# SSD mixer in the odd layer: how the intra-chunk decay matrix is formed from the cumulative sums, and the tiles that feed it

A Trainium2 kernel in Tile, reviewed for correctness before it was run.

## The reference

~~~python
import math
import jax, jax.numpy as jnp
from jax import lax
import numpy as np
D_MODEL = 1024
BATCH = 1
SEQ = 512
DEPTH = 2
N_EVEN = (DEPTH + 1) // 2
N_ODD = DEPTH // 2
EPS = 1e-6
MLA_HEADS = 16
QK_NOPE = 64
QK_ROPE = 32
V_DIM = 64
Q_LORA = 384
KV_LORA = 256
MLA_W = MLA_HEADS * V_DIM
ROPE_THETA = 10000.0
Q_BLOCK = 128
CONV_W = 1024
CONV_K = 31
SSD_HEAD_DIM = 64
SSD_HEADS = 24
SSD_W = SSD_HEADS * SSD_HEAD_DIM
SSD_GROUPS = 4
SSD_HPG = SSD_HEADS // SSD_GROUPS
SSD_STATE = 128
SSD_CONV_K = 5
SSD_CHUNK = 128
XBC_W = SSD_W + 2 * SSD_GROUPS * SSD_STATE
SC_W = 512
SC_K = 3
E_IN = Q_LORA + KV_LORA + QK_ROPE + MLA_W + 3 * CONV_W
O_IN = SSD_W + XBC_W + 2 * SSD_HEADS + 4 * SC_W
kernel_name = "hybrid_mla_conformer_ssd_shortconv_encoder"
def _offsets(*widths):
    out, acc = [], 0
    for w in widths[:-1]:
        acc += w
        out.append(acc)
    return out
def rms_norm(x, g):
    xf = x.astype(jnp.float32)
    y = xf * lax.rsqrt(jnp.mean(xf * xf, axis=-1, keepdims=True) + EPS)
    return (y * g.astype(jnp.float32)).astype(x.dtype)
def layer_norm(x, g, b):
    xf = x.astype(jnp.float32)
    xc = xf - jnp.mean(xf, axis=-1, keepdims=True)
    var = jnp.mean(xc * xc, axis=-1, keepdims=True)
    return (xc * lax.rsqrt(var + EPS) * g.astype(jnp.float32) + b.astype(jnp.float32)).astype(x.dtype)
def dw_conv(u, w):
    k = w.shape[0]
    return lax.conv_general_dilated(
        u, w[:, None, :].astype(u.dtype), window_strides=(1,), padding=[(k // 2, k // 2)],
        dimension_numbers=("NWC", "WIO", "NWC"), feature_group_count=u.shape[-1])
def rope_tables(seq):
    half = QK_ROPE // 2
    inv = ROPE_THETA ** (-jnp.arange(half, dtype=jnp.float32) / half)
    ang = jnp.arange(seq, dtype=jnp.float32)[:, None] * inv[None, :]
    return jnp.cos(ang), jnp.sin(ang)
def apply_rope(x, cos, sin):
    x1, x2 = jnp.split(x, 2, axis=-1)
    cos = cos.astype(x.dtype)
    sin = sin.astype(x.dtype)
    return jnp.concatenate([x1 * cos - x2 * sin, x2 * cos + x1 * sin], axis=-1)
def mla(q_c, kv_c, k_r, w_uq, q_g, w_ukv, kv_g, cos, sin):
    b, s, _ = q_c.shape
    q = (rms_norm(q_c, q_g) @ w_uq).reshape(b, s, MLA_HEADS, QK_NOPE + QK_ROPE)
    q_nope = q[..., :QK_NOPE]
    q_rope = apply_rope(q[..., QK_NOPE:], cos[None, :, None, :], sin[None, :, None, :])
    kv = (rms_norm(kv_c, kv_g) @ w_ukv).reshape(b, s, MLA_HEADS, QK_NOPE + V_DIM)
    k_nope, v = kv[..., :QK_NOPE], kv[..., QK_NOPE:]
    k_rope = apply_rope(k_r, cos[None], sin[None])
    scale = (QK_NOPE + QK_ROPE) ** -0.5
    nb = s // Q_BLOCK
    def to_blocks(t):
        return jnp.moveaxis(t.reshape(b, nb, Q_BLOCK, *t.shape[2:]), 1, 0)
    def attend(blk):
        qn, qr = blk
        sc = jnp.einsum("bqhd,bkhd->bhqk", qn, k_nope) + jnp.einsum("bqhr,bkr->bhqk", qr, k_rope)
        p = jax.nn.softmax(sc.astype(jnp.float32) * scale, axis=-1).astype(v.dtype)
        return jnp.einsum("bhqk,bkhv->bqhv", p, v)
    o = lax.map(attend, (to_blocks(q_nope), to_blocks(q_rope)))
    return jnp.moveaxis(o, 0, 1).reshape(b, s, MLA_W)
def conformer_conv(a, g, w, bias, ln_g, ln_b):
    u = a * jax.nn.sigmoid(g)
    u = dw_conv(u, w) + bias.astype(u.dtype)
    return jax.nn.silu(layer_norm(u, ln_g, ln_b))
def ssd_scan(xs, dt, a, bm, cm):
    b, s, g, r, p = xs.shape
    l = SSD_CHUNK
    c = s // l
    X = (xs * dt[..., None].astype(xs.dtype)).reshape(b, c, l, g, r, p)
    Bc = bm.reshape(b, c, l, g, -1)
    Cc = cm.reshape(b, c, l, g, -1)
    dA = (dt.astype(jnp.float32) * a.astype(jnp.float32)).reshape(b, c, l, g, r)
    a_cs = jnp.cumsum(jnp.moveaxis(dA, 2, -1), axis=-1)
    tri = jnp.tril(jnp.ones((l, l), dtype=bool))
    L = jnp.exp(jnp.where(tri, a_cs[..., :, None] - a_cs[..., None, :], -jnp.inf))
    cb = jnp.einsum("bclgn,bcsgn->bcgls", Cc, Bc)
    M = (cb[:, :, :, None].astype(jnp.float32) * L).astype(X.dtype)
    y_diag = jnp.einsum("bcgrls,bcsgrp->bclgrp", M, X)
    decay_states = jnp.exp(a_cs[..., -1:] - a_cs).astype(X.dtype)
    states = jnp.einsum("bclgn,bcgrl,bclgrp->bcgrpn", Bc, decay_states, X)
    chunk_cs = jnp.cumsum(jnp.pad(a_cs[..., -1], ((0, 0), (1, 0), (0, 0), (0, 0))), axis=1)
    ctri = jnp.tril(jnp.ones((c + 1, c + 1), dtype=bool))[None, :, :, None, None]
    decay_chunk = jnp.exp(jnp.where(ctri, chunk_cs[:, :, None] - chunk_cs[:, None, :], -jnp.inf)).astype(X.dtype)
    states = jnp.pad(states, ((0, 0), (1, 0), (0, 0), (0, 0), (0, 0), (0, 0)))
    entering = jnp.einsum("bzcgr,bcgrpn->bzgrpn", decay_chunk, states)[:, :-1]
    y_off = jnp.einsum("bclgn,bcgrpn,bcgrl->bclgrp", Cc, entering, jnp.exp(a_cs).astype(X.dtype))
    return (y_diag + y_off).reshape(b, s, g, r, p)
def ssd_mixer(z, xbc, dt_f_raw, dt_b_raw, conv_w, conv_b, dt_bias_f, dt_bias_b,
              a_log_f, a_log_b, d_skip, norm_g):
    b, s, _ = xbc.shape
    gn = SSD_GROUPS * SSD_STATE
    xbc = jax.nn.silu(dw_conv(xbc, conv_w) + conv_b.astype(xbc.dtype))
    xs = xbc[..., :SSD_W].reshape(b, s, SSD_GROUPS, SSD_HPG, SSD_HEAD_DIM)
    bm = xbc[..., SSD_W:SSD_W + gn].reshape(b, s, SSD_GROUPS, SSD_STATE)
    cm = xbc[..., SSD_W + gn:].reshape(b, s, SSD_GROUPS, SSD_STATE)
    dt_f = jax.nn.softplus(dt_f_raw + dt_bias_f).reshape(b, s, SSD_GROUPS, SSD_HPG)
    dt_b = jax.nn.softplus(dt_b_raw + dt_bias_b).reshape(b, s, SSD_GROUPS, SSD_HPG)
    a_f = -jnp.exp(a_log_f).reshape(SSD_GROUPS, SSD_HPG)
    a_b = -jnp.exp(a_log_b).reshape(SSD_GROUPS, SSD_HPG)
    flip = lambda t: jnp.flip(t, axis=1)
    y_fwd = ssd_scan(xs, dt_f, a_f, bm, cm)
    y_bwd = flip(ssd_scan(flip(xs), flip(dt_b), a_b, flip(bm), flip(cm)))
    y = y_fwd + y_bwd + d_skip.reshape(SSD_GROUPS, SSD_HPG, 1).astype(xs.dtype) * xs
    y = y.reshape(b, s, SSD_W) * jax.nn.silu(z)
    gw = SSD_W // SSD_GROUPS
    y = rms_norm(y.reshape(b, s, SSD_GROUPS, gw), norm_g.reshape(SSD_GROUPS, gw))
    return y.reshape(b, s, SSD_W)
def short_conv(g_b, g_c, h, w):
    return g_b * dw_conv(g_c * h, w)
def even_layer(x, norm_g, w_in, w_uq, q_g, w_ukv, kv_g, conv_w, conv_b, ln_g, ln_b, w_out, cos, sin):
    u = rms_norm(x, norm_g) @ w_in
    q_c, kv_c, k_r, z_b, glu_a, glu_g, z_a = jnp.split(
        u, _offsets(Q_LORA, KV_LORA, QK_ROPE, MLA_W, CONV_W, CONV_W, CONV_W), axis=-1)
    o_b = mla(q_c, kv_c, k_r, w_uq, q_g, w_ukv, kv_g, cos, sin) * jax.nn.silu(z_b)
    o_a = conformer_conv(glu_a, glu_g, conv_w, conv_b, ln_g, ln_b) * jax.nn.silu(z_a)
    return x + (jnp.concatenate([o_b, o_a], axis=-1) @ w_out).astype(x.dtype)
def odd_layer(x, norm_g, w_in, conv_c_w, conv_c_b, dt_bias_f, dt_bias_b, a_log_f, a_log_b,
              d_skip, ssd_g, conv_d_w, w_out):
    u = rms_norm(x, norm_g) @ w_in
    z_c, xbc, dt_f, dt_b, g_b, g_c, h_d, z_d = jnp.split(
        u, _offsets(SSD_W, XBC_W, SSD_HEADS, SSD_HEADS, SC_W, SC_W, SC_W, SC_W), axis=-1)
    o_c = ssd_mixer(z_c, xbc, dt_f, dt_b, conv_c_w, conv_c_b, dt_bias_f, dt_bias_b,
                    a_log_f, a_log_b, d_skip, ssd_g)
    o_d = short_conv(g_b, g_c, h_d, conv_d_w) * jax.nn.silu(z_d)
    return x + (jnp.concatenate([o_c, o_d], axis=-1) @ w_out).astype(x.dtype)
def setup_inputs(seed: int = 0) -> dict:
    key = jax.random.key(seed)
    ks = iter(jax.random.split(key, 32))
    nrm = lambda shape, scale: jax.random.normal(next(ks), shape, jnp.float32) * scale
    gain = lambda shape: 1.0 + 0.05 * jax.random.normal(next(ks), shape, jnp.float32)
    NE, NO = N_EVEN, N_ODD
    def dt_bias(shape):
        dt = jnp.exp(jax.random.uniform(next(ks), shape, jnp.float32,
                                        minval=math.log(1e-3), maxval=math.log(1e-1)))
        return dt + jnp.log(-jnp.expm1(-dt))
    def a_log(shape):
        return jnp.log(jax.random.uniform(next(ks), shape, jnp.float32, minval=1.0, maxval=16.0))
    return {
        "x": nrm((BATCH, SEQ, D_MODEL), 1.0),
        "norm_e": gain((NE, D_MODEL)),
        "w_in_e": nrm((NE, D_MODEL, E_IN), D_MODEL ** -0.5),
        "w_uq": nrm((NE, Q_LORA, MLA_HEADS * (QK_NOPE + QK_ROPE)), Q_LORA ** -0.5),
        "q_norm": gain((NE, Q_LORA)),
        "w_ukv": nrm((NE, KV_LORA, MLA_HEADS * (QK_NOPE + V_DIM)), KV_LORA ** -0.5),
        "kv_norm": gain((NE, KV_LORA)),
        "conv_a_w": nrm((NE, CONV_K, CONV_W), CONV_K ** -0.5),
        "conv_a_b": nrm((NE, CONV_W), 0.02),
        "ln_a_g": gain((NE, CONV_W)),
        "ln_a_b": nrm((NE, CONV_W), 0.02),
        "w_out_e": nrm((NE, MLA_W + CONV_W, D_MODEL), (MLA_W + CONV_W) ** -0.5),
        "norm_o": gain((NO, D_MODEL)),
        "w_in_o": nrm((NO, D_MODEL, O_IN), D_MODEL ** -0.5),
        "conv_c_w": nrm((NO, SSD_CONV_K, XBC_W), SSD_CONV_K ** -0.5),
        "conv_c_b": nrm((NO, XBC_W), 0.02),
        "dt_bias_f": dt_bias((NO, SSD_HEADS)),
        "dt_bias_b": dt_bias((NO, SSD_HEADS)),
        "a_log_f": a_log((NO, SSD_HEADS)),
        "a_log_b": a_log((NO, SSD_HEADS)),
        "d_skip": gain((NO, SSD_HEADS)),
        "ssd_norm": gain((NO, SSD_W)),
        "conv_d_w": nrm((NO, SC_K, SC_W), SC_K ** -0.5),
        "w_out_o": nrm((NO, SSD_W + SC_W, D_MODEL), (SSD_W + SC_W) ** -0.5),
        "final_norm": gain((D_MODEL,)),
    }
def reference(x, norm_e, w_in_e, w_uq, q_norm, w_ukv, kv_norm, conv_a_w, conv_a_b, ln_a_g, ln_a_b,
              w_out_e, norm_o, w_in_o, conv_c_w, conv_c_b, dt_bias_f, dt_bias_b, a_log_f, a_log_b,
              d_skip, ssd_norm, conv_d_w, w_out_o, final_norm):
    cos, sin = rope_tables(x.shape[1])
    for i in range(DEPTH):
        j = i // 2
        if i % 2 == 0:
            x = even_layer(x, norm_e[j], w_in_e[j], w_uq[j], q_norm[j], w_ukv[j], kv_norm[j],
                           conv_a_w[j], conv_a_b[j], ln_a_g[j], ln_a_b[j], w_out_e[j], cos, sin)
        else:
            x = odd_layer(x, norm_o[j], w_in_o[j], conv_c_w[j], conv_c_b[j], dt_bias_f[j], dt_bias_b[j],
                          a_log_f[j], a_log_b[j], d_skip[j], ssd_norm[j], conv_d_w[j], w_out_o[j])
    return rms_norm(x, final_norm)
_drawn_inputs = setup_inputs
def setup_inputs(seed=0):
    import zlib
    import numpy as np
    out = dict(_drawn_inputs(seed))
    spreads = {}
    factors = {'q_norm': 8.0,
     'kv_norm': 8.0,
     'conv_a_b': 4.955,
     'ln_a_g': 12.315,
     'ln_a_b': 33.08,
     'conv_c_b': 44.442,
     'd_skip': 200.0,
     'norm_o': 2.953,
     'dt_bias_f': 9.47,
     'a_log_f': 14.109,
     'a_log_b': 3.463,
     'ssd_norm': 31.319}
    for name, (base, spread) in spreads.items():
        noise = np.random.default_rng([zlib.crc32(name.encode()), seed]).standard_normal(out[name].shape)
        drawn = base * np.exp(spread * noise) if base else spread * noise
        out[name] = __import__('jax').numpy.asarray(drawn.astype(out[name].dtype))
    for name, factor in factors.items():
        out[name] = (out[name] * factor).astype(out[name].dtype)
    return out
~~~

## The kernel before

This version produced NaN or inf:

~~~text
NonfiniteError: dt.float32@e_5573_set+512:[[1024, 128], [1, 128]]_acted has 7869 nonfinite elements, 48.028564453125%
~~~

Parts that the change does not touch are left out, as marked.

~~~python
from contextlib import ExitStack
import concourse.bass as bass
import concourse.tile as tile
from concourse import mybir
F32 = mybir.dt.float32
F32R = mybir.dt.float32r
I32 = mybir.dt.int32
BF16 = mybir.dt.bfloat16
AF = mybir.ActivationFunctionType
ALU = mybir.AluOpType
AX = mybir.AxisListType
PSUM = bass.MemoryType.PSUM
P = 128
S = 512
NT = 4
D = 1024
KT = 8
EPS = 1e-6
HEADS = 16
QK = 96
NOPE = 64
ROPE = 32
HD = 64
GRP = 4
HPG = 6
GW = 384
SH = 24
PC = {}
# ... lines 29 to 34 left out
NPC = _o
RC = {}
# ... lines 37 to 40 left out
NRC = _o
KC = {}
# ... lines 43 to 46 left out
NKC = _o
def conv_ranges(k):
    r = []
    for j in range(k):
        d = j - k // 2
        if d == 0:
            continue
        lo, hi = max(0, -d), min(S, S - d)
        r.append((j, slice(lo, hi), slice(lo + d, hi + d)))
    return r
EARLY = ("qkv", "a", "g", "uq", "uv", "uk", "zb", "za")
class Weights:
# ... lines 59 to 62 left out
    def _prepare(self):
# ... lines 64 to 67 left out
        raw = self.pool.tile([P, 1152], F32, name="w_raw", tag="w_raw", bufs=self.raw_bufs)[:, :kt * n]
        nc.sync.dma_start(raw, ap)
        hi = self.pool.tile([P, 1152], F32R, name="w_hi", tag="w_hi", bufs=self.bufs)[:, :kt * n]
        lo = self.pool.tile([P, 1152], F32R, name="w_lo", tag="w_lo", bufs=self.bufs)[:, :kt * n]
        nc.scalar.copy(hi, raw)
        eng.tensor_tensor(lo, raw, hi.bitcast(F32), op=ALU.subtract)
        v = lambda t: t.rearrange("p (k n) -> p k n", k=kt)
# ... lines 75 to 83 left out
OUT_E = (list(range(8)), [4, 5, 6, 7, 0, 1, 2, 3])
# ... lines 85 to 92 left out
def weight_slabs(A):
    out = []
    def block(key, ap, n, step):
        for k0 in range(0, ap.shape[1], step):
            k1 = min(k0 + step, ap.shape[1])
            out.append((key, ap[:, k0:k1, :].rearrange("p k n -> p (k n)"), k1 - k0, n))
    for b in range(2):
# ... lines 100 to 133 left out
ODD_TILES = odd_tiles()
def trunk(ctx, tc, A, out, dbg=None):
    nc = tc.nc
    V, G, SC, T = nc.vector, nc.gpsimd, nc.scalar, nc.tensor
    cp = ctx.enter_context(tc.tile_pool(name="const", bufs=1))
    wp = ctx.enter_context(tc.tile_pool(name="wts", bufs=1))
    wd = ctx.enter_context(tc.tile_pool(name="wide", bufs=1))
    dr = ctx.enter_context(tc.tile_pool(name="dr", bufs=1, space=bass.MemoryType.DRAM))
    bg = ctx.enter_context(tc.tile_pool(name="big", bufs=1))
    layer = ExitStack()
    pg = layer.enter_context(tc.tile_pool(name="even", bufs=1, reuse_waits="tile"))
    ps = ctx.enter_context(tc.tile_pool(name="ps", bufs=1, space=PSUM))
    banks = {"acc": 3, "cv": 1, "sb": 2, "tp": 2}
    npage = {"keep": 16, "att": 21, "keys": 4}
    def page(name, tag, dt=F32):
        return pg.tile([P, S], dt, name=name, tag=tag, bufs=npage[tag])
    def wide(name):
        return wd.tile([P, D], F32, name=name, tag="wide", bufs=4)
    def small(shape, name, bufs=2, dt=F32):
        return cp.tile(shape, dt, name=name, tag=name, bufs=bufs)
    def row(name):
        r = cp.tile([P, D], F32, name="gain", tag="gain", bufs=1)
        nc.sync.dma_start(r, A[name])
        return r
    def bank(tag):
        return ps.tile([P, S], F32, name=tag, tag=tag, bufs=banks[tag])
# ... lines 160 to 162 left out
    ne = cp.tile([P, KT], F32, name="ne")
    nc.sync.dma_start(ne, A["ne"])
    warm = cp.tile([P, 1], F32, name="warm")
    V.memset(warm, 0.0)
    SC.activation(warm, warm, AF.Tanh)
    W = Weights(tc, wp, weight_slabs(A), ahead=1, raw_bufs=2, bufs=3)
    kc = cp.tile([P, NKC], F32, name="kc")
    pc = cp.tile([P, NPC], F32, name="pc")
    rc = cp.tile([P, NRC], F32, name="rc")
# ... lines 172 to 195 left out
    def split_psum(hi, lo, src, gain=None):
        if gain is None:
            SC.copy(hi, src)
            V.tensor_tensor(lo, src, hi.bitcast(F32), op=ALU.subtract)
        else:
# ... lines 201 to 222 left out
    def big(name):
        return bg.tile([P, KT, S], F32R, name=name, tag="big", bufs=2)
    def normT(x_tiles, gain, parts, tags):
        hi, lo = big("xT_hi"), big("xT_lo")
        for t in range(NT):
            r, tt = rstd(x_tiles[t], parts[t]), slice(t * P, (t + 1) * P)
            for h in range(2):
                c, hh, kk = page("xn", "keep"), slice(h * S, (h + 1) * S), slice(4 * h, 4 * h + 4)
                V.scalar_tensor_tensor(c, x_tiles[t][:, hh], r, gain[:, hh], op0=ALU.mult, op1=ALU.mult)
                tp = transposed([c[:, k * P:(k + 1) * P] for k in range(4)], tags[t % 2][h])
                split_psum(hi[:, kk, tt], lo[:, kk, tt], tp.rearrange("p (k l) -> p k l", k=4))
# ... lines 234 to 270 left out
    def split_pages(src, new, pair=None):
        hs, ls = [], []
        for n, o in enumerate(src):
            hi, lo = (b[:, n] for b in pair) if pair and n < KT else (new(), new())
            SC.copy(hi, o)
            (V if n % 3 else G).tensor_tensor(lo, o, hi.bitcast(F32), op=ALU.subtract)
            hs.append(hi)
# ... lines 278 to 310 left out
    rd = dr.tile([NT, P], F32, name="rd")
    nc.sync.dma_start(rd.rearrange("t q -> q t"), r4)
    rb = page("rb", "att")
    nc.sync.dma_start(rb, rd.rearrange("(o t) q -> o (t q)", o=1).broadcast_to([P, S]))
    xT = [], []
    xh, xl = big("xT_hi"), big("xT_lo")
    for k in range(KT):
        V.scalar_tensor_tensor(xt[k], xt[k], ne[:, k:k + 1], rb, op0=ALU.mult, op1=ALU.mult)
        SC.copy(xh[:, k], xt[k])
        (V if k % 2 else G).tensor_tensor(xl[:, k], xt[k], xh[:, k].bitcast(F32), op=ALU.subtract)
        xT[0].append(xh[:, k])
        xT[1].append(xl[:, k])
    cos, sin = (kcs(n).rearrange("p (t d) -> p t d", t=4) for n in ("cos", "sin"))
    def rope(dst, src, shape, c, s, name, G=V):
        tmp = pg.tile(shape, F32, name="rope_" + name, tag="rope_" + name, bufs=2)
# ... lines 326 to 331 left out
    kr = pg.tile([P, NT, 96], F32, name="kr")
# ... lines 333 to 355 left out
    cw = pg.tile([P, 8, 31], F32, name="cw")
    G.tensor_scalar(cw.rearrange("p a b -> p (a b)"), pcs("conv_a_w"), 0.5, 0.0, op0=ALU.mult, op1=ALU.add)
    lg = cp.tile([P, 4, 8], F32, name="lg")
# ... lines 359 to 367 left out
    SIDE = (14, 16, 13, 17, 12, 18, 11, 19)
    def conv31(ct, ut):
        c, w = bank("cv"), pg.tile([P, D], F32, name="side", tag="side", bufs=1)
# ... lines 371 to 384 left out
        cs = pg.tile([P, S], F32, name="cs", tag="cs", bufs=1)
        SC.copy(cs, c)
        G.tensor_tensor(ut, cs, side, op=ALU.add)
    QS = float(QK) ** -0.5
    cb = lambda c: c.rearrange("p t (o i d) -> p t o i d", o=1, i=1).broadcast_to([P, NT, 2, 2, ROPE])
    cosb, sinb = cb(cos), cb(sin)
    keys = [[page("k_t", "keys", F32R) for part in range(2)] for j in range(2)]
# ... lines 392 to 394 left out
    QR, KR = (slice(0, 96), slice(64, 192)), (slice(0, 96), slice(0, 128))
    def up_proj():
        q_tm = pg.tile([P, NT, 2, 192], F32, name="q_tm", tag="m6", bufs=2)
        v_tm = pg.tile([P, NT, 256], F32, name="v_tm", tag="v", bufs=2)
# ... lines 399 to 402 left out
        for t, a in mm_tm("uv", cT["kv_norm"], 1, 256, ("acc",) * 4):
            SC.copy(v_tm[:, t], a[:, :256])
        return q_tm, v_tm
    def up_keys():
# ... lines 407 to 427 left out
    sd = dr.tile([8, 2, NT, P], F32, name="sums_d")
    def inverse(p, sums):
# ... lines 430 to 433 left out
        for j in range(2):
            row = sd[p, j].rearrange("(o t) q -> o (t q)", o=1)
            nc.sync.dma_start(inv[j * HD:(j + 1) * HD], row.broadcast_to([HD, S]))
        return inv
    def turn(prs, k):
        pts = []
        for pr in prs:
            tp = transposed([pr[q][:, k * P:(k + 1) * P] for q in range(NT)])
            pt = page("pt", "att")
            (V.tensor_copy if len(pts) else SC.copy)(pt, tp)
            pts.append(pt)
        return pts
# ... lines 446 to 450 left out
                         start=k == 0, stop=k == NT - 1, skip_group_check=True)
        for k in range(NT):
            if k + 2 < NT:
                allp.append(turn(prs, k + 2))
            mms(k)
        return o
    oT = [None] * 16
    u = [glu(), glu()]
    def gate_a(ct):
        z = mm_cm("za", xT)
        oT[8 + ct] = page("oT", "keep")
        gate(oT[8 + ct], z)
    nxt = up_proj()
    up_keys()
    for p in range(8):
        h0 = 2 * (p % 2)
        if h0 == 0:
            q_tm, v_tm = nxt
        sums = small([P, 2, 4], "sums", bufs=2)
        prs = [probs(q_tm, p % 2, j, sums[:, j]) for j in range(2)]
        inv = inverse(p, sums)
        if p < 7:
            up_keys()
        if p < 6:
            u.append(glu())
        else:
            gate_a(2 * p - 12)
            gate_a(2 * p - 11)
        allp = [turn(prs, k) for k in range(2)]
        z = mm_cm("zb", xT)
        if p % 2 == 0:
            pair = wide("oT").rearrange("p (j s) -> p j s", j=2)
        oT[p] = pair[:, p % 2]
        gate(oT[p], z)
        V.tensor_tensor(oT[p], oT[p], inv, op=ALU.mult)
        if p % 2 and p < 7:
            nxt = up_proj()
        o = weigh(prs, allp, v_tm, h0)
        V.tensor_tensor(oT[p], o, oT[p], op=ALU.mult)
    for ct in range(8):
        conv31(ct, u[ct])
    gate_a(4)
    gate_a(5)
    ob = split_pages(oT[:8], lambda: page("o_s", "att", F32R))
    st = [small([P, 2, 6], "bn", bufs=4) for _ in range(NT)]
    for h in range(2):
        for t in range(NT):
            tp = transposed([u[h * 4 + j][:, t * P:(t + 1) * P] for j in range(4)], "tp")
            V.bn_stats(st[t][:, h], tp)
    mv = small([P, NT, 2], "mv", bufs=1)
    rs = small([P, 2, 4], "rs2", bufs=1)
    for t in range(NT):
        V.bn_aggr(mv[:, t], st[t])
    ve = small([P, 4], "ve")
    V.tensor_scalar(ve, mv[:, :, 1], EPS, None, op0=ALU.add)
    rsqrt(rs[:, 0], ve, 4)
    V.tensor_tensor(rs[:, 1], mv[:, :, 0], rs[:, 0], op=ALU.mult)
    ld = dr.tile([2, NT, P], F32, name="ln_d")
    nc.sync.dma_start(ld.rearrange("h t q -> q h t"), rs)
    lb = [page("ln_b", "keys") for _ in range(2)]
    for h in range(2):
        nc.sync.dma_start(lb[h], ld[h].rearrange("(o t) q -> o (t q)", o=1).broadcast_to([P, S]))
    gate_a(6)
    gate_a(7)
    for ct in range(8):
        th, v, y = page("ln_th", "att"), page("ln_v", "att"), u[ct]
        V.tensor_tensor(y, y, lb[0], op=ALU.mult)
        V.tensor_tensor(y, y, lb[1], op=ALU.subtract)
        SC.activation(th, y, AF.Tanh, bias=lg[:, 1, ct:ct + 1], scale=lg[:, 0, ct:ct + 1])
        SC.activation(v, y, AF.Identity, bias=lg[:, 3, ct:ct + 1], scale=lg[:, 2, ct:ct + 1])
        V.scalar_tensor_tensor(v, th, 1.0, v, op0=ALU.add, op1=ALU.mult)
        G.tensor_tensor(oT[8 + ct], oT[8 + ct], v, op=ALU.mult)
    oh, ol = (a + b for a, b in zip(ob, split_pages(oT[8:], None, (big("o_hi"), big("o_lo")))))
    x1 = []
    for t in range(NT):
        x1.append(wide("x1"))
        nc.sync.dma_start(x1[t], A["x"][t * P:(t + 1) * P, :])
    parts = [small([P, 4], "part", bufs=4) for _ in range(NT)]
    for h in range(2):
        c = slice(h * S, (h + 1) * S)
        o = [[p[2 * i + j] for i in OUT_E[h] for j in range(2)] for p in (oh, ol)]
        for t, a in mm_tm("oe", o, 8, 512, four(h), 2 if h else 1):
            V.tensor_tensor(x1[t][:, c], a, x1[t][:, c], op=ALU.add)
            halves_square(parts[t], x1[t], h)
    if dbg == "even":
        for t in range(NT):
            nc.sync.dma_start(out[t * P:(t + 1) * P, :], x1[t])
        layer.close()
        return
    x1d = dr.tile([S, D], F32, name="x1d")
    for t in range(NT):
        nc.sync.dma_start(x1d[t * P:(t + 1) * P, :], x1[t])
    xT = normT(x1, row("norm_o"), parts, (("cv", "acc"), ("acc", "acc")))
    layer.close()
    pg = ctx.enter_context(tc.tile_pool(name="odd", bufs=1, reuse_waits="tile"))
    npage = {"keep": 4}
    def bc(col, n, w):
        return col.rearrange("p (n o) -> p n o", o=1).broadcast_to([P, n, w])
    def over_t(row, n):
        return row.rearrange("p (o n) -> p o n", o=1).broadcast_to([P, NT, n])
    NH = 2 * SH
    def one(shape, name, dt=F32):
        return pg.tile(shape, dt, name=name)
    def tmp(name, tag, bufs, shape=(P, S), dt=F32):
        return pg.tile(list(shape), dt, name=name, tag=tag, bufs=bufs)
    def prow(nm):
        return rc[:, RC[nm][0]:RC[nm][0] + RC[nm][1]]
    zg = [tmp("zg", "zg", GRP, (P, NT, GW)) for _ in range(GRP)]
    dtr = one([P, NT, NH], "dtr")
    taps5, taps3 = conv_ranges(5), conv_ranges(3)
    def conv5(key, i, c):
        z = mm_cm(key, xT)
        w = lambda j: pc[:, PC["conv_c_w"][0] + i * 5 + j:PC["conv_c_w"][0] + i * 5 + j + 1]
        d = tmp("c5t", "c5", 3)
        SC.activation(c, z, AF.Identity, scale=w(2), bias=pcs("conv_c_b", i))
        for j, o, ii in taps5:
            V.scalar_tensor_tensor(c[:, o], z[:, ii], w(j), c[:, o], op0=ALU.mult, op1=ALU.add)
        SC.activation(d, c, AF.Tanh, scale=0.5)
        V.scalar_tensor_tensor(c, d, 1.0, c, op0=ALU.add, op1=ALU.mult)
    oF = [None] * 16
    c4 = lambda t: t.rearrange("p (c l) -> p c l", c=NT)
    inp = [dict() for _ in range(GRP)]
    sc = {}
    def channel_tile(kind, i):
        if kind == "z":
            n = GW if i else GW + NH
            for t, a in mm_tm("z", xT, 3 if i else 4, n, four(1 - i % 2)):
                if not i:
                    V.tensor_tensor(dtr[:, t], a[:, GW:GW + NH], prow("dt_bias"), op=ALU.add)
                gate(zg[i][:, t], a[:, :GW])
        elif kind == "C":
            inp[i]["C"] = tmp("CT", "CT", 2)
            conv5("C", 16 + i, inp[i]["C"])
            inp[i]["x"] = tmp("xs", "xs", 2, (P, NT, GW))
        elif kind == "B":
            bt = tmp("BT", "BT", 1)
            conv5("B", 12 + i, bt)
            tp = transposed([bt[:, t * P:(t + 1) * P] for t in range(NT)], "sb")
            inp[i]["B"], inp[i]["Bt"] = bt, tmp("Bt", "Bt", 1)
            SC.copy(inp[i]["Bt"], tp)
        elif kind == "x":
            c = tmp("c5", "c5", 3)
            conv5("x", i, c)
            tp = transposed([c[:, t * P:(t + 1) * P] for t in range(NT)], "sb")
            g, j = divmod(i, 3)
            SC.copy(inp[g]["x"][:, :, j * P:(j + 1) * P], c4(tp))
        elif kind == "h":
            sc["h"] = tmp("sc_h", "c5", 3)
            SC.copy(sc["h"], mm_cm("h", xT))
        elif kind == "gc":
            z, hp = mm_cm("gc", xT), sc["h"]
            V.tensor_tensor(hp, z, hp, op=ALU.mult)
            c = oF[i] = page("oF", "keep")
            SC.activation(c, hp, AF.Copy, scale=cdw[:, i, 1:2])
            for j, o, ii in taps3:
                V.scalar_tensor_tensor(c[:, o], hp[:, ii], cdw[:, i, j:j + 1], c[:, o], op0=ALU.mult, op1=ALU.add)
        elif kind == "gb":
            z = mm_cm("gb", xT)
            V.tensor_tensor(oF[i], z, oF[i], op=ALU.mult)
        else:
            z = mm_cm("zd", xT)
            gate(sc["h"], z)
            G.tensor_tensor(oF[i], oF[i], sc["h"], op=ALU.mult)
    todo = iter(ODD_TILES)
    def fill(n):
        for _ in range(n):
            kind_i = next(todo, None)
            if kind_i:
                channel_tile(*kind_i)
    fill(2)
    d1, d2, d3, dt = (one([P, NT, NH], n) for n in ("d1", "d2", "d3", "dt"))
    V.scalar_tensor_tensor(d1, dtr, -1.0, dtr, op0=ALU.mult, op1=ALU.min)
    SC.activation(d1, d1, AF.Exp)
    V.tensor_scalar(d2, d1, 2.0, None, op0=ALU.add)
    V.reciprocal(d2, d2)
    V.tensor_tensor(d1, d1, d2, op=ALU.mult)
    V.tensor_tensor(d2, d1, d1, op=ALU.mult)
    V.tensor_scalar(d3, d2, 1.0 / 17, None, op0=ALU.mult)
    for k in (15, 13, 11, 9, 7, 5, 3):
        V.scalar_tensor_tensor(d3, d3, 1.0 / k, d2, op0=ALU.add, op1=ALU.mult)
    V.scalar_tensor_tensor(d3, d3, 1.0, d1, op0=ALU.add, op1=ALU.mult)
    V.tensor_scalar(dtr, dtr, 0.0, None, op0=ALU.max)
    V.scalar_tensor_tensor(dt, d3, 2.0, dtr, op0=ALU.mult, op1=ALU.add)
    aexp = one([P, NH], "aexp")
    SC.activation(aexp, prow("a_log"), AF.Exp)
    V.scalar_tensor_tensor(d1, dt, -1.0, over_t(aexp, NH), op0=ALU.mult, op1=ALU.mult)
    nacs = one([P, NT, NH], "nacs")
    acs = dr.tile([2, SH, S], F32, name="acs")
    back = bank("tp")
    for d in range(2):
        tp = transposed([d1[:, t, d * SH:(d + 1) * SH] for t in range(NT)], "tp", SH)
        cs = tmp("cs", "c5", 3)[:SH]
        for c in range(NT):
            o, i, z = cs[:, c * P:(c + 1) * P], tp[:, c * P:(c + 1) * P], ident[:SH]
            if d:
                o, i = o[:, ::-1], i[:, ::-1]
            V.tensor_tensor_scan(o, i, z, 0.0, op0=ALU.add, op1=ALU.bypass)
        nc.sync.dma_start(acs[d], cs)
        for c in range(NT):
            T.transpose(back[:, c * NH + d * SH:c * NH + (d + 1) * SH], cs[:, c * P:(c + 1) * P], ident[:SH, :SH])
    V.tensor_scalar(nacs, back[:, :NT * NH].rearrange("p (t h) -> p t h", t=NT), -1.0, None, op0=ALU.mult)
    tot = bank("tp")[:, :NT * NH].rearrange("p (t h) -> p t h", t=NT)
    for d, l in ((0, P - 1), (1, 0)):
        T.matmul(tot[:, :, d * SH:(d + 1) * SH], ident[:, l:l + 1].broadcast_to([P, P]),
                 nacs[:, :, d * SH:(d + 1) * SH], start=d == 0, stop=d == 1, skip_group_check=True)
    dec, ea, eA = d2, d3, dtr
    SC.activation(eA, tot, AF.Exp, scale=-1.0)
    V.tensor_tensor(dec, tot, nacs, op=ALU.subtract)
    V.tensor_scalar(dec, dec, -1.0, 0.0, op0=ALU.mult, op1=ALU.min)
    SC.activation(dec, dec, AF.Exp)
    SC.activation(ea, nacs, AF.Exp, scale=-1.0)
    V.tensor_scalar(ea, ea, 0.25, None, op0=ALU.mult)
    V.tensor_scalar(dt, dt, 0.5, None, op0=ALU.mult)
    V.tensor_tensor(dec, dec, dt, op=ALU.mult)
    V.tensor_scalar(d1, dt, 1e-37, None, op0=ALU.max)
    SC.activation(d1, d1, AF.Ln)
    V.tensor_tensor(nacs, nacs, d1, op=ALU.add)
    dsk = one([P, SH], "dsk")
    V.tensor_scalar(dsk, prow("d_skip"), 0.5, None, op0=ALU.mult)
    cdw = one([P, 4, 3], "cdw")
    V.tensor_scalar(cdw.rearrange("p a b -> p (a b)"), pcs("conv_d_w"), 0.5, None, op0=ALU.mult)
    def gw(name, bufs):
        return tmp(name, name, bufs, (P, GW))
    h3 = lambda t: t.rearrange("p (h d) -> p h d", d=HD)
    masks = [kcs(n).rearrange("p (o l) -> p o l", o=1).broadcast_to([P, NT, P]) for n in ("mask_f", "mask_b")]
    def heads(g):
        return [slice(d * SH + g * HPG, d * SH + (g + 1) * HPG) for d in range(2)]
    def ssd_prepare(g):
        CT, BT, Bt, xs = (inp[g][k] for k in ("C", "B", "Bt", "x"))
        hs = heads(g)
        cb = bank("tp")
        for c in range(NT):
            cc = slice(c * P, (c + 1) * P)
            T.matmul(cb[:, cc], BT[:, cc], CT[:, cc], start=c == 0, stop=c == 3, skip_group_check=True)
        cbm = tmp("cbm", "cbm", 2, (P, 2, S))
        for d in range(2):
            V.tensor_tensor(c4(cbm[:, d]), c4(cb), masks[d], op=ALU.mult)
        St = [[None] * NT for _ in range(2)]
        for d in range(2):
            seq = list(range(NT)) if d == 0 else list(range(NT - 1, -1, -1))
            prev = None
            for n, c in enumerate(seq[:-1]):
                w = gw("gt", 4)
                V.tensor_tensor(h3(w), h3(xs[:, c]), bc(dec[:, c, hs[d]], HPG, HD), op=ALU.mult)
                sp = bank("tp")
                T.matmul(sp[:, :GW], Bt[:, c * P:(c + 1) * P], w, start=True, stop=True)
                st = gw("St", 12)
                if prev is None:
                    SC.copy(st, sp[:, :GW])
                else:
                    G.tensor_tensor(h3(st), h3(prev), bc(eA[:, c, hs[d]], HPG, HD), op=ALU.mult)
                    V.tensor_tensor(st, sp[:, :GW], st, op=ALU.add)
                prev = St[d][seq[n + 1]] = st
        return cbm, St
    ahead = []
    def decays(n):
        while len(ahead) <= min(n, SH - 1):
            e = wide("e").rearrange("p (d s) -> p d s", d=2)
            src = acs[:, len(ahead)].rearrange("d (o s) -> o d s", o=1)
            nc.sync.dma_start(e, src.broadcast_to([P, 2, S]))
            ahead.append(e)
    def ssd_pairs(g, cbm, St, fills):
        CT, xs = inp[g]["C"], inp[g]["x"]
        hs = heads(g)
        for j in range(3):
            pr = slice(j * P, (j + 1) * P)
            yd = bank("cv")
            for i in range(2):
                hh = g * HPG + 2 * j + i
                hf, hb = hh, SH + hh
                decays(hh + 2)
                rb, f = ahead[hh], tmp("f", "f", 3)
                for d, hd in ((0, hf), (1, hb)):
                    for c in range(NT):
                        cc = slice(c * P, (c + 1) * P)
                        SC.activation(rb[:, d, cc], rb[:, d, cc], AF.Exp, bias=nacs[:, c, hd:hd + 1])
                V.scalar_tensor_tensor(rb, rb, 1e38, cbm, op0=ALU.min, op1=ALU.mult)
                V.tensor_tensor(f, rb[:, 0], rb[:, 1], op=ALU.add)
                for c in range(NT):
                    o = c * P + i * HD
                    T.matmul(yd[:, o:o + HD], f[:, c * P:(c + 1) * P],
                             xs[:, c, (2 * j + i) * HD:(2 * j + i + 1) * HD],
                             start=(i == 0 and c == 0), stop=(i == 1 and c == NT - 1), skip_group_check=True)
            yt = xs[:, :, pr]
            yd4 = yd.rearrange("p (c h d) -> p c h d", c=NT, h=2)
            y4 = yt.rearrange("p c (h d) -> p c h d", h=2)
            for i in range(2):
                hh = g * HPG + 2 * j + i
                V.scalar_tensor_tensor(y4[:, :, i], y4[:, :, i], dsk[:, hh:hh + 1], yd4[:, :, i],
                                       op0=ALU.mult, op1=ALU.add)
            for d in range(2):
                c0 = 1 - d
                yo = bank("tp")
                for n in range(3):
                    c = c0 + n
                    T.matmul(yo[:, n * P:(n + 1) * P], CT[:, c * P:(c + 1) * P], St[d][c][:, pr],
                             start=n == 0, stop=n == 2, skip_group_check=True)
                yw = gw("gt", 4)
                e2 = ea[:, c0:c0 + 3, hs[d].start + 2 * j:hs[d].start + 2 * j + 2]
                q4 = lambda a: a[:, :GW].rearrange("p (c h d) -> p c h d", c=3, h=2)
                V.tensor_tensor(q4(yw), q4(yo), e2.rearrange("p c (h o) -> p c h o", o=1).broadcast_to([P, 3, 2, HD]),
                                op=ALU.mult)
                yc = yt[:, c0:c0 + 3]
                V.tensor_tensor(yc, yc, yw.rearrange("p (c d) -> p c d", c=3), op=ALU.add)
            zj = zg[g][:, :, pr]
            G.tensor_tensor(yt, yt, zj, op=ALU.mult)
            fill(fills[j])
    def ssd_finish(g):
        xs = inp[g]["x"]
        rs = small([P, 4], "rs")
        ss = small([P, 4], "ss")
        for c in range(NT):
            j = small([P, S], "junk", bufs=1, dt=BF16)
            SC.activation(j[:, :GW], xs[:, c], AF.Square, accum_out=ss[:, c:c + 1])
        mean_eps(ss, ss, GW, 4 * EPS)
        rsqrt(rs, ss, 4)
        for c in range(NT):
            V.tensor_scalar(xs[:, c], xs[:, c], rs[:, c:c + 1], None, op0=ALU.mult)
        for j in range(3):
            i = 3 * g + j
            tp = transposed([xs[:, c, j * P:(j + 1) * P] for c in range(NT)])
            if g < GRP - 1:
                oF[4 + i] = zg[g].rearrange("p c d -> p (c d)")[:, j * S:(j + 1) * S]
                SC.activation(oF[4 + i], tp, AF.Copy, scale=pcs("ssd_norm", i))
            else:
                hi, lo = tmp("o_hi", *(("c5", 3), ("c5", 3), ("CT", 2))[j], dt=F32R), \
                    tmp("o_lo", *(("c5", 3), ("BT", 1), ("CT", 2))[j], dt=F32R)
                split_psum(hi, lo, tp, pcs("ssd_norm", i))
                last.append((hi, lo))
    last = []
    fill(7)
    pre = ssd_prepare(0)
    for g in range(GRP):
        ssd_pairs(g, *pre, ((2, 2, 1), (3, 3, 3), (3, 3, 3), (3, 3, 2))[g])
        if g < GRP - 1:
            pre = ssd_prepare(g + 1)
        ssd_finish(g)
    free = []
    def more():
        if not free:
            free.extend(page("o_s", "keep", F32R) for _ in range(4))
            for _ in range(2):
                z = tmp("o_s", "zg", GRP, (P, NT * GW), F32R)
                free.extend(z[:, k * S:(k + 1) * S] for k in range(3))
        return free.pop(0)
    oh, ol = split_pages(oF[:13], more, (big("o_hi"), big("o_lo")))
    oh, ol = oh + [h for h, _ in last], ol + [l for _, l in last]
    x1 = []
    for t in range(NT):
        x1.append(wide("x1"))
        nc.sync.dma_start(x1[t], x1d[t * P:(t + 1) * P, :])
    fg = row("norm_f")
    parts = [small([P, 4], "part", bufs=4) for _ in range(NT)]
    for h in range(2):
        c = slice(h * S, (h + 1) * S)
        for t, a in mm_tm("oo", (oh, ol), 8, 512, four(h), 3 if h else 1):
            V.tensor_tensor(x1[t][:, c], a, x1[t][:, c], op=ALU.add)
            halves_square(parts[t], x1[t], h)
            if h:
                r = rstd(part=parts[t])
                for i in range(2):
                    o = slice(i * S, (i + 1) * S)
                    if i and t < NT - 1:
                        SC.activation(x1[t][:, o], x1[t][:, o], AF.Copy, scale=r)
                        G.tensor_tensor(x1[t][:, o], x1[t][:, o], fg[:, o], op=ALU.mult)
                    else:
                        V.scalar_tensor_tensor(x1[t][:, o], x1[t][:, o], r, fg[:, o], op0=ALU.mult, op1=ALU.mult)
                    nc.sync.dma_start(out[t * P:(t + 1) * P, o], x1[t][:, o])
def _layouts(inp):
    import numpy as np
    f = lambda n: np.asarray(inp[n])
    c = np.ascontiguousarray
    A = {}
    A["x"] = c(f("x")[0])
    cols = lambda v: v.reshape(-1, P).T
    dw = lambda w: w.T.reshape(-1, P, w.shape[0]).transpose(1, 0, 2).reshape(P, -1)
    pc = {"q_norm": cols(f("q_norm")[0]), "kv_norm": cols(f("kv_norm")[0]),
          "conv_a_w": dw(f("conv_a_w")[0]), "conv_a_b": cols(f("conv_a_b")[0]), "ln_g": cols(f("ln_a_g")[0]),
          "ln_b": cols(f("ln_a_b")[0]), "conv_c_w": dw(f("conv_c_w")[0]),
          "conv_c_b": cols(f("conv_c_b")[0]), "ssd_norm": cols(f("ssd_norm")[0]), "conv_d_w": dw(f("conv_d_w")[0])}
    A["pc"] = c(np.concatenate([pc[n] for n in PC], axis=1))
    row = np.concatenate([f("dt_bias_f")[0], f("dt_bias_b")[0], f("a_log_f")[0], f("a_log_b")[0], f("d_skip")[0]])
    A["rc"] = c(np.broadcast_to(row, (P, NRC)))
    A["xT"] = c(f("x")[0].T.reshape(KT, P, S))
    A["ne"] = c(cols(f("norm_e")[0]))
    for n, v in (("norm_o", f("norm_o")[0]), ("norm_f", f("final_norm"))):
        A[n] = c(np.broadcast_to(v, (P, D)))
    i = np.arange(P)
    half = ROPE // 2
    inv = np.float32(10000.0) ** (-np.arange(half, dtype=np.float32) / np.float32(half))
    ang = (np.arange(S, dtype=np.float32)[:, None] * inv[None, :]).astype(np.float32)
    cs, sn = np.cos(ang), np.sin(ang)
    tok = lambda a: a.reshape(NT, P, ROPE).transpose(1, 0, 2).reshape(P, -1)
    kc = {"ident": np.eye(P), "mask_f": 0.25 * (i[:, None] <= i[None, :]), "mask_b": 0.25 * (i[:, None] >= i[None, :]),
          "cos": tok(np.concatenate([cs, cs], 1)), "sin": tok(np.concatenate([-sn, sn], 1))}
    A["kc"] = c(np.concatenate([kc[n] for n in KC], axis=1).astype(np.float32))
    kp = lambda w: w.reshape(-1, P, w.shape[1])
    cm = lambda w: w.reshape(KT, P, -1, P).transpose(2, 1, 0, 3)
    w = f("w_in_e")[0]
    A["w_qkv"] = c(kp(w[:, :672]).reshape(KT, P, 2, 336).transpose(2, 1, 0, 3))
    t = cm(w[:, 672:])
    first = {"zb": 0, "a": 8, "g": 16, "za": 24}
    order = []
    for k in even_tiles():
        if k in first:
            order.append(first[k])
            first[k] += 1
    A["w_cm_e"] = c(t[order].reshape(32, P, 1024))
    w_uq = f("w_uq")[0].reshape(-1, 8, 2, QK)
    w_uq = np.concatenate([w_uq[:, :, 0], w_uq[:, :, 1, NOPE:], w_uq[:, :, 1, :NOPE]], axis=2).reshape(-1, HEADS * QK)
    A["w_uq"] = c(kp(w_uq).reshape(3, P, 4, 384).transpose(2, 1, 0, 3).reshape(4, P, 1152))
    w = f("w_ukv")[0].reshape(2, P, HEADS, 2, 64)
    A["w_uk"] = c(w[:, :, :, 0].reshape(2, P, 8, 128).transpose(2, 1, 0, 3).reshape(8, P, 256))
    A["w_uv"] = c(w[:, :, :, 1].reshape(2, P, 4, 256).transpose(2, 1, 0, 3).reshape(4, P, 512))
    wo = lambda w, order: c(kp(w)[order].reshape(8, 2, P, 2, 512).transpose(3, 0, 2, 1, 4).reshape(2, 8, P, 1024))
    A["w_out_e"] = wo(f("w_out_e")[0], list(range(16)))
    w = f("w_in_o")[0]
    tm = lambda w: c(kp(w).transpose(1, 0, 2))
    A["w_z0"] = tm(np.concatenate([w[:, :384], w[:, 4096:4144]], axis=1))
    A["w_z"] = c(kp(w[:, 384:1536]).reshape(KT, P, 3, 384).transpose(2, 1, 0, 3))
    t = cm(np.concatenate([w[:, 1536:4096], w[:, 4144:]], axis=1))
    first = {"x": 0, "B": 12, "C": 16, "gb": 20, "gc": 24, "h": 28, "zd": 32}
    order = [first[k] + i for k, i in ODD_TILES if k != "z"]
    A["w_cm_o"] = c(t[order].reshape(36, P, 1024))
    A["w_out_o"] = wo(f("w_out_o")[0], list(range(12, 16)) + list(range(12)))
    return A
def _program(arrays, dbg=None):
    import concourse.bacc as bacc
    nc = bacc.Bacc("TRN2", target_bir_lowering=False, num_devices=1)
    A = {n: nc.dram_tensor("in_" + n, a.shape, mybir.dt.from_np(a.dtype), kind="ExternalInput").ap()
         for n, a in arrays.items()}
    out = nc.dram_tensor("out", (S, D), F32, kind="ExternalOutput").ap()
    with tile.TileContext(nc) as tc, ExitStack() as ctx:
        trunk(ctx, tc, A, out, dbg)
    return nc
def kernel(**inputs):
    from concourse.bass_utils import run_bass_kernel_spmd
    arrays = _layouts(inputs)
    nc = _program(arrays)
    r = run_bass_kernel_spmd(nc, [{"in_" + n: a for n, a in arrays.items()}], core_ids=[0])
    return r.results[0]["out"].reshape(1, S, D)
~~~

## The change

The decay matrix of the SSD scan is exp(acs_l - acs_j) times dt_j, kept only on one triangle. The masked triangle has positive exponents that overflow, so the row of cumulative sums is now clamped with a per-partition copy of the same sums, `acsj`, before the exponential. After the clamp every exponent in the discarded triangle is bounded, the kept triangle is unchanged because the sums are monotone, and the old cap at 1e38 is replaced by a plain multiply with the masked C·B product.

~~~diff
--- before.py
+++ after.py
@@ -647,9 +647,12 @@
             V.tensor_tensor_scan(o, i, z, 0.0, op0=ALU.add, op1=ALU.bypass)
         nc.sync.dma_start(acs[d], cs)
         for c in range(NT):
             T.transpose(back[:, c * NH + d * SH:c * NH + (d + 1) * SH], cs[:, c * P:(c + 1) * P], ident[:SH, :SH])
-    V.tensor_scalar(nacs, back[:, :NT * NH].rearrange("p (t h) -> p t h", t=NT), -1.0, None, op0=ALU.mult)
+    back = back[:, :NT * NH].rearrange("p (t h) -> p t h", t=NT)
+    acsj = one([P, NT, NH], "acsj")
+    SC.copy(acsj, back)
+    V.tensor_scalar(nacs, back, -1.0, None, op0=ALU.mult)
     tot = bank("tp")[:, :NT * NH].rearrange("p (t h) -> p t h", t=NT)
     for d, l in ((0, P - 1), (1, 0)):
         T.matmul(tot[:, :, d * SH:(d + 1) * SH], ident[:, l:l + 1].broadcast_to([P, P]),
                  nacs[:, :, d * SH:(d + 1) * SH], start=d == 0, stop=d == 1, skip_group_check=True)
@@ -664,8 +667,9 @@
     V.tensor_tensor(dec, dec, dt, op=ALU.mult)
     V.tensor_scalar(d1, dt, 1e-37, None, op0=ALU.max)
     SC.activation(d1, d1, AF.Ln)
     V.tensor_tensor(nacs, nacs, d1, op=ALU.add)
+    acsb = acsj.rearrange("p t (d h) -> p d t h", d=2)
     dsk = one([P, SH], "dsk")
     V.tensor_scalar(dsk, prow("d_skip"), 0.5, None, op0=ALU.mult)
     cdw = one([P, 4, 3], "cdw")
     V.tensor_scalar(cdw.rearrange("p a b -> p (a b)"), pcs("conv_d_w"), 0.5, None, op0=ALU.mult)
@@ -719,13 +723,15 @@
                 hh = g * HPG + 2 * j + i
                 hf, hb = hh, SH + hh
                 decays(hh + 2)
                 rb, f = ahead[hh], tmp("f", "f", 3)
+                rb4 = rb.rearrange("p d (c l) -> p d c l", c=NT)
+                V.tensor_tensor(rb4, rb4, acsb[:, :, :, hh:hh + 1].broadcast_to([P, 2, NT, P]), op=ALU.min)
                 for d, hd in ((0, hf), (1, hb)):
                     for c in range(NT):
                         cc = slice(c * P, (c + 1) * P)
                         SC.activation(rb[:, d, cc], rb[:, d, cc], AF.Exp, bias=nacs[:, c, hd:hd + 1])
-                V.scalar_tensor_tensor(rb, rb, 1e38, cbm, op0=ALU.min, op1=ALU.mult)
+                V.tensor_tensor(rb, rb, cbm, op=ALU.mult)
                 V.tensor_tensor(f, rb[:, 0], rb[:, 1], op=ALU.add)
                 for c in range(NT):
                     o = c * P + i * HD
                     T.matmul(yd[:, o:o + HD], f[:, c * P:(c + 1) * P],
~~~

## The check

The check is the build for the chip, then a run in the instruction-level simulator with its race detector on. The run must end, and the outputs must be finite and agree with the reference within bounds. The ways it can end:

A. it passes
B. a data race: two accesses to the same memory (SBUF, PSUM or DRAM) that nothing orders, a PSUM bank conflict among them
C. a semaphore race: a wait that different increments can meet, or an increment or clear that is not ordered with a wait and can change what the wait sees
D. deadlock or hang: instructions wait on each other for ever, whether the build finds the cycle, the simulator stops, or the run times out
E. NaN or inf turns up in an output or on the way
F. wrong values: finite, but they differ from the reference by more than the check allows
G. a read of memory that was never written or still holds another tile's data, or an access out of bounds
H. the build refuses the kernel: no space, an operand or instruction that the hardware rules do not allow, or a check of the builder such as low-precision accumulation
I. the chip stops the program with an error

## The review, before the run

**Clamp direction.** `d1` is `-dt * aexp`, which is never positive, so the forward scan never rises with l and the reversed scan never rises as l moves away from the chunk end. On the kept triangle `acs_l <= acs_j`, so `min` returns `acs_l`. On the other triangle it returns `acs_j`. The mask in `cbm` then zeroes that part. Safe.

**Overflow.** The exponent is at most `acs_j + nacs_j`, where `nacs_j` is the rounded value of `-acs_j + ln(dt/2)`. The backward dt is of order ten at most, so the exponential stays in the tens. `dec` is capped at 0, and `ea` and `eA` are exponentials of non-positive sums. `aexp` reaches about exp(39), which is finite. The earlier inf is closed.

**Layout.** `back` is indexed `c*NH + d*SH + h`, and `acsb` is `p d t h` of the same order. `acsb[:, :, :, hh:hh+1]` therefore matches `nacs[:, c, hd]` for `hf = hh` and `hb = SH + hh`. `rb4` is `[P, 2, 4, 128]`. Three free dimensions with a zero-step last one already occur in the `q4(yw)` multiply. Safe.

**Ordering.** `acsj` has one writer, `SC.copy(acsj, back)`, and is never rewritten. ACT and DVE both read `back`, as they already both read `tot` for `eA` and `dec`; Tile orders accesses to a bank. Each `e` tile goes DMA, DVE min, eight ACT exponentials, DVE multiply, DVE add, all tracked on one tile. `decays(hh + 2)` keeps three of four `wide` slots in use, as before. No manual semaphore is involved.

**Space.** `acsj` costs 768 bytes per partition. The odd pool sums to roughly 103 KB by the visible tiles, below the even pool that used the same region. Safe.

**Uninitialised reads.** The eight transposes fill all 192 columns of `back` before either read. Safe.

**Numerics, the least trusted place.** `V.tensor_tensor(nacs, nacs, d1, op=ALU.add)` folds ln(dt/2) into `-acs_j` in fp32. The exponential then cancels `acs_j` against it. On the diagonal the result should be dt/2, but ln(dt/2) survives only to one ulp of `acs_j`. The clamp does not change this, whereas the reference multiplies by dt separately and its diagonal is exactly exp(0).

- Backward heads: `a_log_b * 3.463` gives a up to about 14,800 and a median near 1,650. Chunk sums are about 4e4 typically and near 8e5 at worst. Half an ulp is 0.002 to 0.03, so diagonal terms are off by a few tenths of a percent, and by up to about 3 percent in the steepest heads.
- Forward heads: `dt_bias_f * 9.47` lies between about -65 and -21, and `a_log_f * 14.109` reaches 39. With `norm_o * 2.953`, the raw dt has a spread near 3, so a chunk sum is about exp(9) times the head's base rate.
- A head with U above about 10 and a bias near -21 to -28 reaches `|acs|` above 2^29 = 5.4e8, where an ulp is 64. There ln(dt/2) near -22 rounds away completely.
- In that case the diagonal weight is exp(0) = 1 in place of about 3e-10. The error in y is about 2·cb·x. With C·B near 150, this rivals the `d_skip` term of about 200·x.
- The chance per head is about 3 to 4 percent, so over 24 heads at least one such head is somewhat more likely than not. The result is finite and badly wrong in 64 channels. RMS normalisation and the output projection then spread it.

The old 1e38 cap did not address this cancellation either. The drawn values cannot be evaluated by reading, so a pass remains possible if no forward head is steep enough and the bound tolerates the backward rounding.

Chances: A 0.35, B 0.02, C 0.01, D 0.01, E 0.04, F 0.53, G 0.01, H 0.02, I 0.01.

Forecast: F

## The result

The version gave wrong values.

~~~text
output 0 (1, 512, 1024): relative error 4.570e-02 (under 2e-2 is asked for); farthest at (0, 496, 802): -2.9804840087890625 for -2.250225305557251
~~~

## The repair

A later version passed the same check. Against the failing version:

~~~diff
--- before.py
+++ after.py
@@ -642,59 +642,53 @@
         cs = tmp("cs", "c5", 3)[:SH]
         for c in range(NT):
             o, i, z = cs[:, c * P:(c + 1) * P], tp[:, c * P:(c + 1) * P], ident[:SH]
             if d:
                 o, i = o[:, ::-1], i[:, ::-1]
             V.tensor_tensor_scan(o, i, z, 0.0, op0=ALU.add, op1=ALU.bypass)
         nc.sync.dma_start(acs[d], cs)
         for c in range(NT):
             T.transpose(back[:, c * NH + d * SH:c * NH + (d + 1) * SH], cs[:, c * P:(c + 1) * P], ident[:SH, :SH])
-    back = back[:, :NT * NH].rearrange("p (t h) -> p t h", t=NT)
-    acsj = one([P, NT, NH], "acsj")
-    SC.copy(acsj, back)
-    V.tensor_scalar(nacs, back, -1.0, None, op0=ALU.mult)
+    V.tensor_scalar(nacs, back[:, :NT * NH].rearrange("p (t h) -> p t h", t=NT), -1.0, None, op0=ALU.mult)
     tot = bank("tp")[:, :NT * NH].rearrange("p (t h) -> p t h", t=NT)
     for d, l in ((0, P - 1), (1, 0)):
         T.matmul(tot[:, :, d * SH:(d + 1) * SH], ident[:, l:l + 1].broadcast_to([P, P]),
                  nacs[:, :, d * SH:(d + 1) * SH], start=d == 0, stop=d == 1, skip_group_check=True)
     dec, ea, eA = d2, d3, dtr
     SC.activation(eA, tot, AF.Exp, scale=-1.0)
     V.tensor_tensor(dec, tot, nacs, op=ALU.subtract)
     V.tensor_scalar(dec, dec, -1.0, 0.0, op0=ALU.mult, op1=ALU.min)
     SC.activation(dec, dec, AF.Exp)
     SC.activation(ea, nacs, AF.Exp, scale=-1.0)
     V.tensor_scalar(ea, ea, 0.25, None, op0=ALU.mult)
     V.tensor_scalar(dt, dt, 0.5, None, op0=ALU.mult)
     V.tensor_tensor(dec, dec, dt, op=ALU.mult)
-    V.tensor_scalar(d1, dt, 1e-37, None, op0=ALU.max)
-    SC.activation(d1, d1, AF.Ln)
-    V.tensor_tensor(nacs, nacs, d1, op=ALU.add)
-    acsb = acsj.rearrange("p t (d h) -> p d t h", d=2)
+    nacsb = nacs.rearrange("p t (d h) -> p d t h", d=2)
     dsk = one([P, SH], "dsk")
     V.tensor_scalar(dsk, prow("d_skip"), 0.5, None, op0=ALU.mult)
     cdw = one([P, 4, 3], "cdw")
     V.tensor_scalar(cdw.rearrange("p a b -> p (a b)"), pcs("conv_d_w"), 0.5, None, op0=ALU.mult)
     def gw(name, bufs):
         return tmp(name, name, bufs, (P, GW))
     h3 = lambda t: t.rearrange("p (h d) -> p h d", d=HD)
     masks = [kcs(n).rearrange("p (o l) -> p o l", o=1).broadcast_to([P, NT, P]) for n in ("mask_f", "mask_b")]
     def heads(g):
         return [slice(d * SH + g * HPG, d * SH + (g + 1) * HPG) for d in range(2)]
     def ssd_prepare(g):
         CT, BT, Bt, xs = (inp[g][k] for k in ("C", "B", "Bt", "x"))
         hs = heads(g)
         cb = bank("tp")
         for c in range(NT):
             cc = slice(c * P, (c + 1) * P)
             T.matmul(cb[:, cc], BT[:, cc], CT[:, cc], start=c == 0, stop=c == 3, skip_group_check=True)
-        cbm = tmp("cbm", "cbm", 2, (P, 2, S))
+        cbm = [tmp("cbm", "cbm", 4) for _ in range(2)]
         for d in range(2):
-            V.tensor_tensor(c4(cbm[:, d]), c4(cb), masks[d], op=ALU.mult)
+            V.tensor_tensor(c4(cbm[d]), c4(cb), masks[d], op=ALU.mult)
         St = [[None] * NT for _ in range(2)]
         for d in range(2):
             seq = list(range(NT)) if d == 0 else list(range(NT - 1, -1, -1))
             prev = None
             for n, c in enumerate(seq[:-1]):
                 w = gw("gt", 4)
                 V.tensor_tensor(h3(w), h3(xs[:, c]), bc(dec[:, c, hs[d]], HPG, HD), op=ALU.mult)
                 sp = bank("tp")
                 T.matmul(sp[:, :GW], Bt[:, c * P:(c + 1) * P], w, start=True, stop=True)
@@ -717,27 +711,31 @@
         CT, xs = inp[g]["C"], inp[g]["x"]
         hs = heads(g)
         for j in range(3):
             pr = slice(j * P, (j + 1) * P)
             yd = bank("cv")
             for i in range(2):
                 hh = g * HPG + 2 * j + i
                 hf, hb = hh, SH + hh
                 decays(hh + 2)
-                rb, f = ahead[hh], tmp("f", "f", 3)
-                rb4 = rb.rearrange("p d (c l) -> p d c l", c=NT)
-                V.tensor_tensor(rb4, rb4, acsb[:, :, :, hh:hh + 1].broadcast_to([P, 2, NT, P]), op=ALU.min)
+                rb, f = ahead[hh], tmp("f", "f", 3, (P, 2, S))
                 for d, hd in ((0, hf), (1, hb)):
                     for c in range(NT):
                         cc = slice(c * P, (c + 1) * P)
-                        SC.activation(rb[:, d, cc], rb[:, d, cc], AF.Exp, bias=nacs[:, c, hd:hd + 1])
-                V.tensor_tensor(rb, rb, cbm, op=ALU.mult)
-                V.tensor_tensor(f, rb[:, 0], rb[:, 1], op=ALU.add)
+                        SC.activation(f[:, d, cc], cbm[d][:, cc], AF.Copy, scale=dt[:, c, hd:hd + 1])
+                rb4 = rb.rearrange("p d (c l) -> p d c l", c=NT)
+                V.tensor_tensor(rb4, rb4, nacsb[:, :, :, hh:hh + 1].broadcast_to([P, 2, NT, P]), op=ALU.add)
+                e = rb[:, 0]
+                V.tensor_tensor(e, rb[:, 0], rb[:, 1], op=ALU.min)
+                SC.activation(e, e, AF.Exp)
+                V.tensor_tensor(f[:, 0], f[:, 0], f[:, 1], op=ALU.add)
+                f = f[:, 0]
+                V.tensor_tensor(f, e, f, op=ALU.mult)
                 for c in range(NT):
                     o = c * P + i * HD
                     T.matmul(yd[:, o:o + HD], f[:, c * P:(c + 1) * P],
                              xs[:, c, (2 * j + i) * HD:(2 * j + i + 1) * HD],
                              start=(i == 0 and c == 0), stop=(i == 1 and c == NT - 1), skip_group_check=True)
             yt = xs[:, :, pr]
             yd4 = yd.rearrange("p (c h d) -> p c h d", c=NT, h=2)
             y4 = yt.rearrange("p c (h d) -> p c h d", h=2)
             for i in range(2):
~~~

## Which parts matter

Each of these was run through the same check:

- only the part of the repair at lines 726 to 728 (from `rb, f = ahead[hh], tmp("f", "f", 3)`) of the failing version: was refused by the build ("AssertionError: tensor_tensor free size mismatch: AP[0] has 1024 elements per partition, AP[1] has 512 elements per partition /   line 893, in kernel: nc = _program(arrays) /   line 888, in _program: trunk(ctx, tc, A, out, dbg)")
- the repair without its part at lines 651 to 654 (from `back = back[:, :NT * NH].rearrange("p (t h) -> p t h", t=NT)`) of the failing version: passed the check
- the repair without its part at lines 689 to 691 (from `cbm = tmp("cbm", "cbm", 2, (P, 2, S))`) of the failing version: was refused by the build ("AssertionError: activation partition size mismatch: AP[0] has 128 partitions, AP[1] has 2 partitions /   line 893, in kernel: nc = _program(arrays) /   line 888, in _program: trunk(ctx, tc, A, out, dbg)")

## Why

**The fault.** The change keeps the line that folds ln(dt/2) into the negated cumulative sum: `V.tensor_tensor(nacs, nacs, d1, op=ALU.add)`, after `SC.activation(d1, d1, AF.Ln)`. In fp32, `nacs` then holds round(-acs_j + ln(dt_j/2)). `SC.activation(rb[:, d, cc], rb[:, d, cc], AF.Exp, bias=nacs[:, c, hd:hd + 1])` adds the clamped `acs_l` back. The large terms cancel, but the bits of the logarithm lost in the first rounding do not return.

The weight should be exp(acs_l - acs_j)·dt_j/2. What comes out is that value times e to a rounding error of up to half an ulp of `acs_j`:

- |acs_j| near 4e4: half an ulp is 2^-9, about 0.2 percent on the weight.
- |acs_j| near 8e5: half an ulp is 2^-5, about 3 percent.
- |acs_j| above 2^29: an ulp is at least 64, so a logarithm near -22 vanishes. A diagonal weight of about 3e-10 becomes exp(0) = 1.

The setup scales `a_log_f` by 14.109 and `a_log_b` by 3.463, which makes such sums possible. The reference never cancels this way. It multiplies `xs` by `dt` separately, and its diagonal exponent is exactly zero.

The clamp that the change added is exact. `min` returns `acs_l` on the kept triangle and bounds the other, so the earlier NaN or inf is gone and the error is finite: 4.570e-02 against 2e-2.

**What the repair does.** It deletes the three lines with the 1e-37 floor, `AF.Ln` and the add. `nacs` stays the plain negated sum. `dt` enters as a factor: `SC.activation(f[:, d, cc], cbm[d][:, cc], AF.Copy, scale=dt[:, c, hd:hd + 1])`. The exponent is now a difference of two sums, exactly zero where they are equal. That cures the arithmetic; it does not hide the error.

The repair also drops the clamp. It forms both directions' differences and takes `V.tensor_tensor(e, rb[:, 0], rb[:, 1], op=ALU.min)`. Off the diagonal the direction that is masked out has a difference of at least zero and the kept one at most zero, so `min` selects the kept one. One `Exp` serves both directions and cannot overflow. On kept entries this equals what the clamp gave, so the accuracy gain comes from taking the logarithm out of the sum.

**What the runs of parts say.** The repair without lines 651 to 654 passed, so removing `acsj` and its copy is only cleanup. Lines 726 to 728 alone were refused at 1024 against 512 elements: `f` becomes `(P, 2, S)` while `V.tensor_tensor(f, rb[:, 0], rb[:, 1], op=ALU.add)` still writes all of it from halves. The repair without the `cbm` part was refused because `cbm[d]` needs the list. These two refusals show that pieces depend on each other in shape; they say nothing about accuracy.

**Not settled.** No run removes the logarithm alone. Keeping the clamp, leaving `nacs` plain and multiplying `dt` into the product should also pass (not run). The check does not say whether the 4.570e-02 comes from a few very steep forward heads or from smaller errors across many heads.

## On a chip

The wrong values would appear on a chip too, with no error raised, because the rounding is ordinary fp32 arithmetic. The Trainium skill's pages "VectorE: DVE Perf Modes" and "ScalarE: Activation LUTs" both give fp32 as the internal compute format, and the rest follows from the code. Nothing shown was run on a chip.

## The review in hindsight

The forecast F was right, with the right cause. The deciding step was to go past the clamp, which it showed to be exact, to the unchanged line `V.tensor_tensor(nacs, nacs, d1, op=ALU.add)` and to state that "ln(dt/2) survives only to one ulp of `acs_j`". It then put the scaled inputs into numbers, and the repair removes that line along with the two that compute the logarithm.

The size of the damage was less well founded. "The result is finite and badly wrong in 64 channels" rests on a figure of "C·B near 150" for which no derivation is given, and on a head steep enough being drawn. The measured error is a little over twice the bound. It neither confirms nor excludes such a head.

## What to carry to other kernels

When a kernel moves a factor into an exponent as a logarithm, compare the size of the other term in that sum with the logarithm: the logarithm is kept only to about half an ulp of the larger term, and that becomes a relative error in the factor. Put the check's scaled inputs into that comparison. A change that bounds an exponent can cure overflow and still leave such cancellation as it was, so NaN turning into finite values is no sign that the numbers are right. Subtract the large terms from each other first and apply the factor by multiplication, as the passing version does, and check separately that the exponential of the difference stays in range without the factor.
